# A change to a kernel

A Trainium2 kernel in Tile. Each change is traced through the code before it is run; then its result is given, and at the end why.

## The inputs

From the reference program:

~~~python
D_MODEL = 1024
BATCH = 1
SEQ = 256
DEPTH = 2
D_CONV = D_MODEL
CONV_GROUPS = 8
SHORT_CONV_K = 3
D_RNN = D_MODEL
RNN_HEADS = 4
RNN_HEAD_DIM = D_RNN // RNN_HEADS
RNN_CONV_K = 4
LRU_C = 8.0
N_BRANCH = 2
D_FF = 2816
D_IN = 3 * D_CONV + 2 * D_RNN + N_BRANCH * D_MODEL
SPLITS = (D_CONV, 2 * D_CONV, 3 * D_CONV, 3 * D_CONV + D_RNN, 3 * D_CONV + 2 * D_RNN)
ALPHA = (2.0 * DEPTH) ** 0.25
BETA = (8.0 * DEPTH) ** -0.25
LN_EPS = 1e-5
kernel_name = "hybrid_shortconv_rglru_macaron_deepnorm"
_drawn_inputs = setup_inputs
def setup_inputs(seed: int = 0) -> dict:
    key = jax.random.key(seed)
    ks = jax.random.split(key, 20)
    f32 = jnp.float32
    nrm = lambda k, shape, scale: jax.random.normal(k, shape, f32) * scale
    x = jax.random.normal(ks[0], (BATCH, SEQ, D_MODEL), f32)
    w_in = nrm(ks[1], (DEPTH, D_MODEL, D_IN), D_MODEL ** -0.5)
    b_merge = nrm(ks[2], (DEPTH, N_BRANCH * D_MODEL), 0.1)
    sc_w = nrm(ks[3], (DEPTH, SHORT_CONV_K, D_CONV), SHORT_CONV_K ** -0.5)
    rc_w = nrm(ks[4], (DEPTH, RNN_CONV_K, D_RNN), RNN_CONV_K ** -0.5)
    rc_b = nrm(ks[5], (DEPTH, D_RNN), 0.02)
    rg_w = nrm(ks[6], (DEPTH, 2, RNN_HEADS, RNN_HEAD_DIM, RNN_HEAD_DIM), RNN_HEAD_DIM ** -0.5)
    rg_b = nrm(ks[7], (DEPTH, 2, D_RNN), 0.1)
    u = jax.random.uniform(ks[8], (DEPTH, D_RNN), f32, 0.9, 0.999)
    s_a = u ** (1.0 / LRU_C)
    a_param = jnp.log(s_a) - jnp.log1p(-s_a)
    w_out_conv = nrm(ks[9], (DEPTH, D_CONV, D_MODEL), D_CONV ** -0.5)
    w_out_rnn = nrm(ks[10], (DEPTH, D_RNN, D_MODEL), D_RNN ** -0.5)
    w_o = nrm(ks[11], (DEPTH, D_MODEL, D_MODEL), BETA * D_MODEL ** -0.5)
    ffn_w1 = nrm(ks[12], (DEPTH, 2, D_MODEL, 2 * D_FF), D_MODEL ** -0.5)
    ffn_w2 = nrm(ks[13], (DEPTH, 2, D_FF, D_MODEL), BETA * D_FF ** -0.5)
    ln_g = 1.0 + nrm(ks[14], (DEPTH, 3, D_MODEL), 0.02)
    ln_b = nrm(ks[15], (DEPTH, 3, D_MODEL), 0.02)
    return {"x": x, "w_in": w_in, "b_merge": b_merge, "sc_w": sc_w, "rc_w": rc_w,
            "rc_b": rc_b, "rg_w": rg_w, "rg_b": rg_b, "a_param": a_param,
            "w_out_conv": w_out_conv, "w_out_rnn": w_out_rnn, "w_o": w_o,
            "ffn_w1": ffn_w1, "ffn_w2": ffn_w2, "ln_g": ln_g, "ln_b": ln_b}
def setup_inputs(seed=0):
    import zlib
    import numpy as np
    out = dict(_drawn_inputs(seed))
    spreads = {}
    factors = {'b_merge': 5.035, 'rc_b': 3.927, 'rg_b': 8.0}
    for name, (base, spread) in spreads.items():
        noise = np.random.default_rng([zlib.crc32(name.encode()), seed]).standard_normal(out[name].shape)
        drawn = base * np.exp(spread * noise) if base else spread * noise
        out[name] = __import__('jax').numpy.asarray(drawn.astype(out[name].dtype))
    for name, factor in factors.items():
        out[name] = (out[name] * factor).astype(out[name].dtype)
    return out
~~~

## The kernel

This version passes the check below.

~~~python
import math
from contextlib import ExitStack, nullcontext
import concourse.bass as bass
import concourse.tile as tile
from concourse import mybir
from concourse.masks import make_identity
from concourse._compat import with_exitstack
F32 = mybir.dt.float32
F32R = mybir.dt.float32r
AF = mybir.ActivationFunctionType
ALU = mybir.AluOpType
P = 128
NBUF = 6
NRAW = 4
NSLOT = 14
LAG = 3
LOOK = 6
WARM = 8
NFILL = 2
AHEAD = 400
MIX = [
    (t.rstrip("0123"), int(t[-1]) if t[-1].isdigit() else 0)
    for t in (
        "c0 x0 v0 x1 x2 x3 rg0 c1 rg1 b0 v1 rg2 b1 rg3 sqrt c2 v2 b2 c3 v3 b3 lru0 gb0 lru1 "
        "wc0 wc1 wc2 lru2 wc3 ga0 ga1 lru3 ga2 ga3 y0 y1 y2 y3 gb1 gb2 gb3 wr0 wr1 wr2 wr3"
    ).split()
]
class Unit:
    def __init__(self, srcs, shape):
        self.srcs, self.shape = srcs, shape
@with_exitstack
def trunk_kernel(
    ctx: ExitStack,
    tc: tile.TileContext,
    x: bass.AP,
    w_in: bass.AP,
    b_merge: bass.AP,
    sc_w: bass.AP,
    rc_w: bass.AP,
    rc_b: bass.AP,
    rg_w: bass.AP,
    rg_b: bass.AP,
    a_param: bass.AP,
    w_out_conv: bass.AP,
    w_out_rnn: bass.AP,
    w_o: bass.AP,
    ffn_w1: bass.AP,
    ffn_w2: bass.AP,
    ln_g: bass.AP,
    ln_b: bass.AP,
    out: bass.AP,
):
    nc = tc.nc
    _, S, D = x.shape
    DEPTH = w_in.shape[0]
    DFF = ffn_w2.shape[2]
    NT = S // P
    KD = D // P
    KF = DFF // P
    NPF = KF // 2
    ALPHA = (2.0 * DEPTH) ** 0.25
    EPS = 1e-5
    GC = math.sqrt(2.0 / math.pi)
    NPAIR = KD // 2
    const = ctx.enter_context(tc.tile_pool(name="const", bufs=1))
    praw = ctx.enter_context(tc.tile_pool(name="praw", bufs=NRAW))
    phi = ctx.enter_context(tc.tile_pool(name="phi", bufs=NBUF))
    plo = ctx.enter_context(tc.tile_pool(name="plo", bufs=NBUF))
    act = ctx.enter_context(tc.tile_pool(name="act", bufs=NSLOT))
    small = ctx.enter_context(tc.tile_pool(name="small", bufs=4))
    pw = ctx.enter_context(tc.tile_pool(name="pw", bufs=8, space=bass.MemoryType.PSUM))
    def slot(name, dt=F32):
        return act.tile([P, 2, S], dt, tag="s", name=name)
    def bank(name):
        return pw.tile([P, 512], F32, tag="w", name=name)
    def f(ap):
        return ap.bitcast(F32)
    ident = const.tile([P, P], F32, name="ident")
    xtok = const.tile([P, NT, D], F32, name="xtok")
    xh = const.tile([P, KD, S], F32R, name="xh")
    xl = const.tile([P, KD, S], F32R, name="xl")
    yh = const.tile([P, KD * S + 128], F32R, name="yh")
    yl = const.tile([P, KD * S + 128], F32R, name="yl")
    gB = const.tile([P, D], F32, name="gB")
    bB = const.tile([P, D], F32, name="bB")
    NV = 13 * KD
    O_BM, O_SC, O_RC, O_RB, O_RG, O_A = 0, 2 * KD, 5 * KD, 9 * KD, 10 * KD, 12 * KD
    vec = const.tile([P, DEPTH, NV], F32, name="vec")
    hbm = const.tile([P, DEPTH, 2 * KD], F32, name="hbm")
    hrg = const.tile([P, DEPTH, 2 * KD], F32, name="hrg")
    sp2 = const.tile([P, DEPTH, KD], F32, name="sp2")
    tiny = const.tile([P, 1], F32, name="tiny")
    mhalf = const.tile([P, 1], F32, name="mhalf")
    def load_x(hh):
        for t in range(NT):
            cols = slice(hh * 512, (hh + 1) * 512)
            nc.sync.dma_start(out=xtok[:, t, cols], in_=x[0, t * P : (t + 1) * P, cols])
    rows = []
    def load_vectors():
        r = slot("rows")[:NV, :, :P]
        for src, o, n in (
            (b_merge, O_BM, 2 * KD),
            (sc_w.rearrange("l k d -> l (k d)"), O_SC, 3 * KD),
            (rc_w.rearrange("l k d -> l (k d)"), O_RC, 4 * KD),
            (rc_b, O_RB, KD),
            (rg_b.rearrange("l k d -> l (k d)"), O_RG, 2 * KD),
            (a_param, O_A, KD),
        ):
            nc.sync.dma_start(out=r[o : o + n], in_=src.rearrange("l (r p) -> r l p", p=P))
        rows.extend(r[:, l, :] for l in range(DEPTH))
    def vectors_pe():
        ps = bank("vps")
        for l in range(DEPTH):
            nc.tensor.transpose(ps[:, l * NV : (l + 1) * NV], rows[l], ident[:NV, :NV])
        nc.scalar.copy(vec.rearrange("p l v -> p (l v)"), ps[:, : DEPTH * NV])
    def vectors_post():
        nc.vector.tensor_scalar_mul(hbm, vec[:, :, O_BM : O_BM + 2 * KD], 0.5)
        nc.vector.tensor_scalar_mul(hrg, vec[:, :, O_RG : O_RG + 2 * KD], 0.5)
        a = vec[:, :, O_A : O_A + KD]
        shp = [P, DEPTH, KD]
        t = {n: const.tile(shp, F32, name=f"sp_{n}") for n in ("na", "e", "base", "d", "q", "acc")}
        nc.vector.scalar_tensor_tensor(t["na"], a, -1.0, a, op0=ALU.mult, op1=ALU.min)
        nc.gpsimd.memset(t["base"], math.e)
        nc.gpsimd.tensor_tensor(t["e"], t["base"], t["na"], op=ALU.pow)
        nc.vector.tensor_scalar_add(t["d"], t["e"], 2.0)
        nc.vector.reciprocal(t["d"], t["d"])
        nc.vector.tensor_mul(t["d"], t["d"], t["e"])
        nc.vector.tensor_mul(t["q"], t["d"], t["d"])
        nc.vector.tensor_scalar_mul(t["acc"], t["q"], 1.0 / 19)
        for n in (17, 15, 13, 11, 9, 7, 5, 3):
            nc.vector.scalar_tensor_tensor(
                t["acc"], t["acc"], 1.0 / n, t["q"], op0=ALU.add, op1=ALU.mult
            )
        nc.vector.scalar_tensor_tensor(t["acc"], t["acc"], 1.0, t["d"], op0=ALU.add, op1=ALU.mult)
        nc.vector.tensor_scalar(t["na"], a, -1.0, 0.0, op0=ALU.mult, op1=ALU.max)
        nc.vector.scalar_tensor_tensor(
            t["na"], t["acc"], 2.0, t["na"], op0=ALU.mult, op1=ALU.add
        )
        nc.vector.tensor_scalar_mul(sp2, t["na"], 2.0)
    units = []
    last_mm = [None]
    gate = [None, 0]
    def unit(srcs, shape):
        units.append(Unit(srcs, shape))
        return units[-1]
    def unit_a(w, c0):
        return unit([(0, w[:, c0 : c0 + 256].rearrange("(k p) c -> p k c", p=P))], (KD, 256))
    def unit_b(w, q):
        return unit([(0, w[q * 256 : (q + 1) * 256, :].rearrange("(k p) c -> p k c", p=P))], (2, D))
    def unit_half(parts, h):
        n = 512 // len(parts)
        srcs = []
        for i, (w, c0) in enumerate(parts):
            s = w[h * 512 : (h + 1) * 512, c0 : c0 + n].rearrange("(k p) c -> p k c", p=P)
            srcs.append((i * n, s))
        return unit(srcs, (4, 512))
    def load_unit(u, parts=1):
        u.raw = praw.tile([P, 2048], F32, tag="raw", name="raw")
        u.hi = phi.tile([P, 2048], F32R, tag="hi", name="hi")
        u.lo = plo.tile([P, 2048], F32R, tag="lo", name="lo")
        view = lambda t: t.rearrange("p (a b) -> p a b", b=u.shape[-1])
        u.h, u.l = view(u.hi), view(u.lo)
        n = u.shape[0] // parts
        for i in range(parts):
            ks = slice(i * n, (i + 1) * n)
            for c0, src in u.srcs:
                u.load = nc.sync.dma_start(out=view(u.raw)[:, ks, c0 : c0 + src.shape[-1]], in_=src[:, ks])
    def high(u, i=0, parts=1, copy=None):
        part = slice(i * 2048 // parts, (i + 1) * 2048 // parts)
        (copy or nc.scalar.copy)(u.hi[:, part], u.raw[:, part])
    def low(u, i=0, parts=1):
        part = slice(i * 2048 // parts, (i + 1) * 2048 // parts)
        with tc.issue_after(gate[0]) if gate[1] else nullcontext():
            nc.vector.tensor_sub(u.lo[:, part], u.raw[:, part], f(u.hi[:, part]))
        gate[1] = max(gate[1] - 1, 0)
    def emit_unit(u):
        load_unit(u)
        high(u)
        low(u)
    def mm(ps, lhs, rhs, first, last):
        last_mm[0] = nc.tensor.matmul(ps, lhs, rhs, start=first, stop=last).ins
        return last_mm[0]
    def mm_cols(ps, u, c, xs, first=True, last=True):
        for k, ah, al in xs:
            mm(ps, u.h[:, k, c : c + P], ah, first and k == xs[0][0], False)
        for k, ah, al in xs:
            mm(ps, u.h[:, k, c : c + P], al, False, False)
        for k, ah, al in xs:
            mm(ps, u.l[:, k, c : c + P], ah, False, last and k == xs[-1][0])
    def row(t, k, n, shift=0):
        return t[:, shift + k * S : shift + (k + n) * S]
    def split(name, v, j=NPAIR, shift=0):
        if j < NPAIR:
            h, lo = (row(t, 2 * j, 2, shift).rearrange("p (a b) -> p a b", b=S) for t in (yh, yl))
        else:
            h, lo = slot(name + "h", F32R), slot(name + "l", F32R)
        nc.scalar.copy(h, v)
        nc.vector.tensor_sub(lo, v, f(h))
        return h, lo
    steps = []
    def step(pe=None, post=None, free=0, need=()):
        steps.append((pe, post, free, need))
    def x_pairs():
        return [(k, xh[:, k, :], xl[:, k, :]) for k in range(KD)]
    def warm_up(n):
        ps = bank("warm")
        for i in range(n):
            nc.tensor.matmul(ps, warm[:, :P], warm, start=True, stop=True)
    def turn(t, hh):
        ps = bank("xT")
        for i in range(4):
            c = 4 * hh + i
            nc.tensor.transpose(ps[:, i * P : (i + 1) * P], xtok[:, t, c * P : (c + 1) * P], ident)
        v = ps.rearrange("p (k s) -> p k s", s=P)
        dh = xh[:, 4 * hh : 4 * hh + 4, t * P : (t + 1) * P]
        dl = xl[:, 4 * hh : 4 * hh + 4, t * P : (t + 1) * P]
        nc.scalar.copy(dh, v)
        return dl, v, dh
    def rest(dl, v, dh):
        return nc.vector.tensor_sub(dl, v, f(dh))
    def transpose_x(t, hh):
        return rest(*turn(t, hh))
    def load_gb(l, n, behind):
        with tc.issue_after(behind.load.ins):
            nc.sync.dma_start(out=gB, in_=ln_g[l, n : n + 1, :].broadcast_to([P, D]))
            nc.sync.dma_start(out=bB, in_=ln_b[l, n : n + 1, :].broadcast_to([P, D]))
    def layer_norm(t, acc, c, last):
        st = small.tile([P, len(acc), 6], F32, tag="st", name="st")
        mv = small.tile([P, 2], F32, tag="mv", name="mv")
        rs = small.tile([P, 1], F32, tag="rs", name="rs")
        z = xtok[:, t, :]
        for i, (c0, n, ps) in enumerate(acc):
            zc = z[:, c0 : c0 + n]
            nc.vector.scalar_tensor_tensor(zc, ps, c, zc, op0=ALU.mult, op1=ALU.add)
            nc.vector.bn_stats(st[:, i, :], zc)
        nc.vector.bn_aggr(mv, st)
        nc.vector.tensor_scalar_add(rs, mv[:, 1:2], EPS)
        nc.gpsimd.tensor_tensor(rs, rs, mhalf, op=ALU.pow)
        for hh in range(2):
            s_ = slice(hh * 512, (hh + 1) * 512)
            nc.vector.scalar_tensor_tensor(z[:, s_], z[:, s_], mv[:, 0:1], gB[:, s_], op0=ALU.subtract, op1=ALU.mult)
            nc.vector.scalar_tensor_tensor(z[:, s_], z[:, s_], rs, bB[:, s_], op0=ALU.mult, op1=ALU.add)
            if last:
                nc.sync.dma_start(out=out[0, t * P : (t + 1) * P, s_], in_=z[:, s_])
            elif t == 0:
                transpose_x(t, hh)
    def form_b(us, stat, c, l, n, last):
        Q = len(us)
        cuts = [[(0, 512), (512, 512)] for _ in range(NT)]
        if last:
            cuts[NT - 1] = [(0, 512), (512, 256), (768, 256)]
        acc = {}
        def pe(q, t, i):
            c0, n_ = cuts[t][i]
            if q == 0:
                acc[t, i] = bank("acc")[:, :n_]
            for kk in range(2):
                sh, sl = stat(q, kk, t)
                wh, wl = us[q].h[:, kk, c0 : c0 + n_], us[q].l[:, kk, c0 : c0 + n_]
                mm(acc[t, i], sh, wh, q == 0 and kk == 0, False)
                mm(acc[t, i], sl, wh, False, False)
                mm(acc[t, i], sh, wl, False, q == Q - 1 and kk == 1)
        for q in range(Q - LAG):
            step(lambda q=q: [pe(q, t, i) for t in range(NT) for i in range(len(cuts[t]))],
                 (lambda: load_gb(l, n, us[0])) if q == 0 else None, 1, [us[q]])
        for t in range(NT):
            for i in range(len(cuts[t])):
                for q in range(Q - LAG, Q):
                    free = int(last and t == NT - 1 and i == len(cuts[t]) - 1)
                    step(lambda q=q, t=t, i=i: pe(q, t, i), None, free, [us[q]])
            def norm(t=t):
                with tc.high_priority(offset=AHEAD):
                    layer_norm(t, [(*cuts[t][i], acc[t, i]) for i in range(len(cuts[t]))], c, last)
            step(None, norm)
    def filler(us, post, tokens_first):
        ps, behind = {}, [None]
        nb = len(us) // 2
        def pe(t, b, h, lo_=0, hi_=3):
            if h == 0 and lo_ == 0:
                ps[t, b] = bank("fill")
            u, p_, o = us[2 * b + h], ps[t, b], t * P
            ks = [4 * h + kk for kk in range(4)]
            for n, (x_, w_) in list(enumerate(((xh, u.h), (xl, u.h), (xh, u.l))))[lo_:hi_]:
                for kk, k in enumerate(ks):
                    ins = mm(p_, x_[:, k, o : o + P], w_[:, kk, :], n == 0 and k == 0, n == 2 and k == KD - 1)
            behind[0] = ins
        def turn_second():
            with tc.high_priority(offset=AHEAD), tc.issue_after(behind[0]):
                transpose_x(1, 0)
                gate[:] = [transpose_x(1, 1).ins, LAG]
        def opening():
            for t in range(NT):
                ps[t, 0] = bank("fill")
            def go(h, i, act, w, last=False):
                for t in range(NT):
                    for kk in (2 * i, 2 * i + 1):
                        k = 4 * h + kk
                        first = act is xh and w is us[0].h and k == 0
                        mm(ps[t, 0], act[:, k, t * P : (t + 1) * P], w[:, kk, :], first, last and k == KD - 1)
            with tc.manual_schedule(engines={nc.tensor.engine, nc.scalar.engine, nc.vector.engine}):
                warm_up(WARM)
                xs = [turn(t, 0) for t in range(NT)]
                warm_up(WARM // 2 - 1)
                rest(*xs[0])
                for h in range(2):
                    u = us[h]
                    for i in range(2):
                        high(u, i, 2, nc.vector.tensor_copy if h + i == 0 else None)
                        go(h, i, xh, u.h)
                        if h + i == 0:
                            rest(*xs[1])
                        if (h, i) == (0, 1):
                            xs = [turn(t, 1) for t in range(NT)]
                        if h == 1 and i == 0:
                            for x_ in xs:
                                rest(*x_)
                        low(u, i, 2)
                        go(h, i, xl, u.h)
                        go(h, i, xh, u.l, last=True)
        order = [(t, b, h) for t in range(NT) for b in range(nb) for h in range(2)]
        if not tokens_first:
            step(opening, lambda: [post(t, 0, ps[t, 0]) for t in range(NT)], 2, us[:2])
            order = [(t, b, h) for b in range(1, nb) for h in range(2) for t in range(NT)]
        for i, (t, b, h) in enumerate(order):
            if tokens_first and i == len(order) // 2 - 1:
                step(lambda t=t, b=b, h=h: pe(t, b, h, 0, 2))
                step(turn_second, None, LAG)
                step(lambda t=t, b=b, h=h: pe(t, b, h, 2, 3), lambda t=t, b=b: post(t, b, ps[t, b]), 0, [us[2 * b + h]])
                continue
            step(lambda t=t, b=b, h=h: pe(t, b, h), (lambda t=t, b=b: post(t, b, ps[t, b])) if h == 1 else None,
                 int(t == 1), [us[2 * b + h]])
        step(None, lambda: nc.scalar.mul(xtok, xtok, ALPHA))
    def ffn(l, i, n, last):
        w1, w2 = ffn_w1[l, i], ffn_w2[l, i]
        hs = {}
        opens = (l, i) == (0, 0)
        nfill = NFILL if opens else 1
        fill = [unit_half([(w1, 256 * b), (w1, DFF + 256 * b)], h) for b in range(nfill) for h in range(2)]
        ga, up = {}, {}
        for j in range(nfill, NPF):
            ga[j] = unit_a(w1, 256 * j)
            up[j] = unit_a(w1, DFF + 256 * j)
        us = [unit_b(w2, q) for q in range(NPF)]
        def swish(g, u, shape, name):
            v = slot(name)
            o = v.rearrange("p a b -> p (a b)")[:, : shape]
            nc.scalar.activation(o, g, AF.Tanh, scale=0.5)
            nc.vector.scalar_tensor_tensor(o, o, 1.0, g, op0=ALU.add, op1=ALU.mult)
            nc.vector.tensor_mul(o, o, u)
            return v
        tok = {}
        def post_fill(t, b, ps):
            tok[t, b] = swish(ps[:, 0:256], ps[:, 256:512], 256, "hf")
        filler(fill, post_fill, not opens)
        def fill_transposes(b):
            ps = bank("hT")
            h, lo = slot("h0h", F32R), slot("h0l", F32R)
            for t in range(NT):
                v = tok[t, b].rearrange("p a b -> p (a b)")
                for c in range(2):
                    with tc.issue_after(last_mm[0]):
                        nc.tensor.transpose(
                            ps[:, c * S + t * P : c * S + (t + 1) * P], v[:, c * P : (c + 1) * P], ident
                        )
            p3 = ps.rearrange("p (c s) -> p c s", s=S)
            nc.scalar.copy(h, p3)
            nc.vector.tensor_sub(lo, p3, f(h))
            hs[b] = h, lo
        banks = {}
        def pe(j, which, u):
            b = bank("gu")
            banks[j, which] = b
            for c in range(2):
                mm_cols(b[:, c * S : (c + 1) * S], u, c * P, x_pairs())
        def post(j):
            v = swish(banks[j, 0], banks[j, 1], 512, "hv")
            hs[j] = split("h", v, j - 5 if 5 <= j < 9 else NPAIR, 16)
        for j in range(nfill, NPF):
            step(lambda j=j: pe(j, 0, ga[j]), None, 1, [ga[j]])
            if 1 <= j - nfill <= nfill:
                step(lambda b=j - nfill - 1: fill_transposes(b))
            step(lambda j=j: pe(j, 1, up[j]), lambda j=j: post(j), 1, [up[j]])
        form_b(us, lambda q, kk, t: [v[:, kk, t * P : (t + 1) * P] for v in hs[q]], 0.25, l, n, last)
    def mixer(l, n):
        w = w_in[l]
        fill = [unit_half([(w, 3 * D)], h) for h in range(2)]
        cols = {"c": (w, D), "v": (w, 2 * D), "b": (w, 0), "x": (w, 3 * D), "y": (w, 4 * D), "ga": (w, 5 * D), "gb": (w, 6 * D),
                "wc": (w_out_conv[l], 0), "wr": (w_out_rnn[l], 0)}
        U = {}
        for key, j in MIX:
            if key in cols and (key, j) not in (("x", 0), ("x", 1)):
                U[key, j] = unit_a(cols[key][0], cols[key][1] + 256 * j)
            elif (key, j) == ("rg", 0):
                for g in range(2):
                    U["rg", g] = unit(
                        [(0, rg_w[l, g].rearrange("h (i p) j -> p (h i) j", p=P))], (2 * NPAIR, 256)
                    )
        us = [unit_b(w_o[l], q) for q in range(NPAIR)]
        V = lambda o, c: vec[:, l, o + c : o + c + 1]
        T = {}
        B = {}
        def post_fill(t, b, ps):
            T["xt", t, b] = slot("xt").rearrange("p a b -> p (a b)")
            nc.scalar.copy(T["xt", t, b], ps)
        filler(fill, post_fill, True)
        def x_transposes(j):
            B["x", j] = bank("x")
            for c in range(2):
                for t in range(NT):
                    o = (j % 2) * 256 + c * P
                    with tc.issue_after(last_mm[0]):
                        nc.tensor.transpose(
                            B["x", j][:, c * S + t * P : c * S + (t + 1) * P], T["xt", t, j // 2][:, o : o + P], ident
                        )
        def proj(key, j):
            b = bank(key)
            B[key, j] = b
            for c in range(2):
                mm_cols(b[:, c * S : (c + 1) * S], U[key, j], c * P, x_pairs())
        def ch(b, c):
            return b[:, c * S : (c + 1) * S]
        def post_x(j):
            ps, xc = B["x", j], slot("xc")
            for c in range(2):
                g = 2 * j + c
                nc.scalar.activation(
                    xc[:, c, :], ch(ps, c), AF.Identity, scale=V(O_RC + 3 * KD, g), bias=V(O_RB, g)
                )
                for d in (1, 2, 3):
                    nc.vector.scalar_tensor_tensor(
                        xc[:, c, d:], ch(ps, c)[:, : S - d], V(O_RC + (3 - d) * KD, g), xc[:, c, d:],
                        op0=ALU.mult, op1=ALU.add,
                    )
            T["xc", j] = xc
            with tc.high_priority(offset=AHEAD):
                T["xs", j] = split("xc", xc, j)
        def post_c(j):
            T["cs", j] = slot("cs")
            nc.scalar.copy(T["cs", j].rearrange("p a b -> p (a b)"), B["c", j])
        def post_v(j):
            cv, o = T["cs", j], slot("cvc")
            flat = cv.rearrange("p a b -> p (a b)")
            nc.vector.tensor_mul(flat, flat, B["v", j])
            for c in range(2):
                g = 2 * j + c
                nc.scalar.activation(o[:, c, :], cv[:, c, :], AF.Copy, scale=V(O_SC + 2 * KD, g))
                for d in (1, 2):
                    nc.vector.scalar_tensor_tensor(
                        o[:, c, d:], cv[:, c, : S - d], V(O_SC + (2 - d) * KD, g), o[:, c, d:],
                        op0=ALU.mult, op1=ALU.add,
                    )
            T["cvc", j] = o
        def post_b(j):
            o = T["cvc", j].rearrange("p a b -> p (a b)")
            nc.vector.tensor_mul(o, o, B["b", j])
            T["yc", j] = split("yc", T["cvc", j], j)
        def rg(g, hd):
            b = bank("rg")
            B["rg", g] = b
            h, lo = T["xs", hd]
            for c in range(2):
                mm_cols(ch(b, c), U["rg", g], c * P, [(2 * hd + i, h[:, i, :], lo[:, i, :]) for i in range(2)])
        def post_rg(hd):
            ti, s = slot("ti"), slot("s")
            for c in range(2):
                ck = 2 * hd + c
                nc.scalar.activation(
                    ti[:, c, :], ch(B["rg", 0], c), AF.Tanh, scale=0.5, bias=hrg[:, l, ck : ck + 1]
                )
            for c in range(2):
                ck = 2 * hd + c
                nc.scalar.activation(
                    s[:, c, :], ch(B["rg", 1], c), AF.Tanh, scale=0.5, bias=hrg[:, l, KD + ck : KD + ck + 1]
                )
            for c in range(2):
                ck = 2 * hd + c
                sp = sp2[:, l, ck : ck + 1]
                nc.scalar.activation(s[:, c, :], s[:, c, :], AF.Tanh, scale=sp, bias=sp)
            xc = T["xc", hd]
            nc.vector.scalar_tensor_tensor(xc, ti, 1.0, xc, op0=ALU.add, op1=ALU.mult)
            T["s", hd] = s
        def sqrt_all():
            for hd in range(NPAIR):
                T["y", hd] = slot("y")
                nc.scalar.activation(T["y", hd], T["s", hd], AF.Sqrt, bias=tiny)
        def lru(hd):
            s, y, e = T["s", hd], T["y", hd], T["xc", hd]
            d, q, a = slot("d"), slot("q"), slot("a")
            nc.scalar.activation(q, y, AF.Square)
            nc.vector.scalar_tensor_tensor(d, s, 1.0, y, op0=ALU.add, op1=ALU.mult)
            nc.vector.reciprocal(d, d)
            nc.vector.tensor_add(q, q, s)
            nc.vector.tensor_mul(q, q, d)
            nc.scalar.activation(a, q, AF.Square)
            nc.vector.scalar_tensor_tensor(a, s, 1.0, a, op0=ALU.add, op1=ALU.mult)
            nc.scalar.activation(a, a, AF.Copy, scale=-0.5, bias=1.0)
            nc.vector.tensor_mul(q, q, e)
            nc.vector.tensor_copy(q[:, :, 0:1], e[:, :, 0:1])
            for c in range(2):
                nc.vector.tensor_tensor_scan(d[:, c, :], a[:, c, :], q[:, c, :], 0.0, op0=ALU.mult, op1=ALU.add)
            T["h", hd] = d
        def post_y(j):
            ps, v = B["y", j], slot("gv")
            o = v.rearrange("p a b -> p (a b)")
            nc.scalar.activation(o, ps, AF.Square)
            nc.scalar.activation(o, o, AF.Copy, scale=0.044715, bias=1.0)
            nc.vector.tensor_mul(o, o, ps)
            nc.scalar.activation(o, o, AF.Tanh, scale=GC)
            nc.vector.scalar_tensor_tensor(o, o, 1.0, ps, op0=ALU.add, op1=ALU.mult)
            nc.vector.tensor_mul(v, v, T["h", j])
            T["yr", j] = split("yr", v, j)
        def gate(key, j, o):
            t = slot(key)
            for c in range(2):
                ck = o + 2 * j + c
                nc.scalar.activation(
                    t[:, c, :], ch(B[key, j], c), AF.Tanh, scale=0.5, bias=hbm[:, l, ck : ck + 1]
                )
            T[key, j] = t
        def out_proj(key, src, j):
            b = bank(key)
            B[key, j] = b
            xs = [(k, row(yh, k, 1), row(yl, k, 1)) for k in range(KD)]
            for c in range(2):
                for part in (xs,) if src == "yc" else (xs[: KD - 2], xs[KD - 2 :]):
                    mm_cols(ch(b, c), U[key, j], c * P, part, part[0][0] == 0, part[-1][0] == KD - 1)
        def post_wc(j):
            T["ya", j] = slot("ya")
            nc.scalar.copy(T["ya", j].rearrange("p a b -> p (a b)"), B["wc", j])
        def post_ga(j):
            gate("ga", j, 0)
            y = T["ya", j]
            nc.vector.scalar_tensor_tensor(y, T["ga", j], 1.0, y, op0=ALU.add, op1=ALU.mult)
        def post_gb(j):
            gate("gb", j, KD)
        def post_wr(j):
            m = T["gb", j]
            t = m.rearrange("p a b -> p (a b)")
            nc.vector.scalar_tensor_tensor(t, t, 1.0, B["wr", j], op0=ALU.add, op1=ALU.mult)
            nc.vector.scalar_tensor_tensor(m, m, 0.25, T["ya", j], op0=ALU.mult, op1=ALU.add)
            T["m", j] = split("m", m)
        post = {"x": post_x, "c": post_c, "v": post_v, "b": post_b, "rg": post_rg, "y": post_y, "wc": post_wc,
                "ga": post_ga, "gb": post_gb, "wr": post_wr}
        for key, j in MIX:
            after = lambda key=key, j=j: post[key](j)
            if key == "sqrt":
                step(None, sqrt_all)
            elif key == "lru":
                step(None, lambda j=j: lru(j))
            elif key == "x" and j < 2:
                step(lambda j=j: x_transposes(j), after)
            elif key == "rg":
                step(lambda j=j: (rg(0, j), rg(1, j)), after, 2 * int(j == NPAIR - 1), [U["rg", 0], U["rg", 1]])
            elif key in ("wc", "wr"):
                src = {"wc": "yc", "wr": "yr"}[key]
                step(lambda key=key, j=j, src=src: out_proj(key, src, j), after, 1, [U[key, j]])
            else:
                step(lambda key=key, j=j: proj(key, j), after, 1, [U[key, j]])
        form_b(us, lambda q, kk, t: [v[:, kk, t * P : (t + 1) * P] for v in T["m", q]], 0.5, l, n, False)
    for l in range(DEPTH):
        ffn(l, 0, 0, False)
        mixer(l, 1)
        ffn(l, 1, 2, l == DEPTH - 1)
    nc.scalar.preload_act_table(AF.Tanh)
    make_identity(nc, ident)
    warm = act.tile([P, 2 * S], F32R, tag="s", name="warm")
    nc.vector.memset(f(warm), 1.0)
    nc.vector.memset(tiny, 1e-30)
    nc.vector.memset(mhalf, -0.5)
    for hh in range(2):
        load_x(hh)
        load_unit(units[hh], 2)
    done, freed = 2, 0
    for i, (pe, post, free, need) in enumerate(steps):
        while i and done < min(len(units), freed + LOOK):
            emit_unit(units[done])
            done += 1
            if done == 4:
                load_vectors()
        if pe:
            pe()
        if post:
            post()
        freed += free
        if i == 2:
            vectors_pe()
            vectors_post()
_INS = ["x", "w_in", "b_merge", "sc_w", "rc_w", "rc_b", "rg_w", "rg_b", "a_param",
        "w_out_conv", "w_out_rnn", "w_o", "ffn_w1", "ffn_w2", "ln_g", "ln_b"]
_OUTS = [((1, 256, 1024), "float32")]
def kernel(**inputs):
    import numpy as _np
    import concourse.bacc as _bacc
    import concourse.tile as _tile
    from concourse import mybir as _mybir
    from concourse.bass_utils import run_bass_kernel_spmd as _run
    nc = _bacc.Bacc("TRN2", target_bir_lowering=False, num_devices=1)
    arrays, args = {}, []
    for name in _INS:
        a = _np.ascontiguousarray(inputs[name])
        arrays[f"in_{name}_dram"] = a
        args.append(nc.dram_tensor(f"in_{name}_dram", a.shape, _mybir.dt.from_np(a.dtype), kind="ExternalInput").ap())
    for i, (shape, dtype) in enumerate(_OUTS):
        dt = _mybir.dt.from_np(_np.dtype(dtype))
        args.append(nc.dram_tensor(f"out_{i}_dram", shape, dt, kind="ExternalOutput").ap())
    with _tile.TileContext(nc) as tc:
        trunk_kernel(tc, *args)
    r = _run(nc, [arrays], core_ids=[0])
    got = tuple(r.results[0][f"out_{i}_dram"] for i in range(len(_OUTS)))
    return got[0]
~~~

## The check

Each version is built for the chip and then run in the instruction-level simulator with its race detector on. The run must end, and the outputs must be finite and agree with the reference within bounds. A version can fail by a data race, a semaphore race, a deadlock, NaN or inf, wrong values, a read of memory that it has not written, or a refusal by the build. The simulator fills memory that was never written with NaN and refuses most reads of bytes that still belong to an earlier tile. Tile gives a tile its slot at its first write; tiles of one tag take their slots in the order in which the code first writes them, while other ready work may be reordered; a deadlock over slots is found when the kernel is built. The race detector takes semaphore waits and drains, with what follows from them, as order. Queue order serves between TensorE's matmuls and transposes, except in the row-tile case below; on another engine it does not order a compute instruction's write after an earlier compute instruction's read, whatever the distance. It also counts as data races, when nothing orders them, two engines on one PSUM bank and 32-partition quadrant, reads included; two matmuls from different row tiles of one tiling mode into one bank and quadrant; and two Pool instructions in which different Q7 cores both read or both write the same 16 partitions, the cores being counted from each operand's start partition. A wait on an engine's compute instruction covers its earlier compute instructions. Most reads of SBUF or PSUM bytes last written under another tensor's name are refused, padding included.

## Change 1, to the kernel above

~~~diff
--- before.py
+++ after.py
@@ -13,6 +13,8 @@
 NBUF = 6
 NRAW = 4
 NSLOT = 14
+PAD = 0
+OFF = 0
 LAG = 3
 LOOK = 6
 WARM = 8
@@ -21,13 +23,13 @@
 MIX = [
     (t.rstrip("0123"), int(t[-1]) if t[-1].isdigit() else 0)
     for t in (
-        "c0 x0 v0 x1 x2 x3 rg0 c1 rg1 b0 v1 rg2 b1 rg3 sqrt c2 v2 b2 c3 v3 b3 lru0 gb0 lru1 "
-        "wc0 wc1 wc2 lru2 wc3 ga0 ga1 lru3 ga2 ga3 y0 y1 y2 y3 gb1 gb2 gb3 wr0 wr1 wr2 wr3"
+        "c0 x0 x1 v0 x2 x3 rg0 c1 rg1 b0 v1 rg2 b1 rg3 sqrt c2 v2 b2 c3 v3 b3 lru0 lru1 "
+        "wc0 wc1 wc2 lru2 wc3 ga0 ga1 lru3 ga2 ga3 y0 y1 y2 y3 gb2 gb3 gb0 gb1 wr0 wr1 wr2 wr3"
     ).split()
 ]
 class Unit:
     def __init__(self, srcs, shape):
-        self.srcs, self.shape = srcs, shape
+        self.srcs, self.shape, self.off = srcs, shape, 0
 @with_exitstack
 def trunk_kernel(
     ctx: ExitStack,
@@ -153,11 +155,13 @@
         for i, (w, c0) in enumerate(parts):
             s = w[h * 512 : (h + 1) * 512, c0 : c0 + n].rearrange("(k p) c -> p k c", p=P)
             srcs.append((i * n, s))
-        return unit(srcs, (4, 512))
+        u = unit(srcs, (4, 512))
+        u.off = OFF
+        return u
     def load_unit(u, parts=1):
         u.raw = praw.tile([P, 2048], F32, tag="raw", name="raw")
-        u.hi = phi.tile([P, 2048], F32R, tag="hi", name="hi")
-        u.lo = plo.tile([P, 2048], F32R, tag="lo", name="lo")
+        u.hi = phi.tile([P, 2048 + PAD], F32R, tag="hi", name="hi")[:, u.off : u.off + 2048]
+        u.lo = plo.tile([P, 2048 + PAD], F32R, tag="lo", name="lo")[:, u.off : u.off + 2048]
         view = lambda t: t.rearrange("p (a b) -> p a b", b=u.shape[-1])
         u.h, u.l = view(u.hi), view(u.lo)
         n = u.shape[0] // parts
@@ -244,7 +248,7 @@
                 nc.sync.dma_start(out=out[0, t * P : (t + 1) * P, s_], in_=z[:, s_])
             elif t == 0:
                 transpose_x(t, hh)
-    def form_b(us, stat, c, l, n, last):
+    def form_b(us, stat, c, l, n, last, between=None):
         Q = len(us)
         cuts = [[(0, 512), (512, 512)] for _ in range(NT)]
         if last:
@@ -263,6 +267,8 @@
         for q in range(Q - LAG):
             step(lambda q=q: [pe(q, t, i) for t in range(NT) for i in range(len(cuts[t]))],
                  (lambda: load_gb(l, n, us[0])) if q == 0 else None, 1, [us[q]])
+            if q == 1 and between:
+                step(between)
         for t in range(NT):
             for i in range(len(cuts[t])):
                 for q in range(Q - LAG, Q):
@@ -340,7 +346,8 @@
         for j in range(nfill, NPF):
             ga[j] = unit_a(w1, 256 * j)
             up[j] = unit_a(w1, DFF + 256 * j)
-        us = [unit_b(w2, q) for q in range(NPF)]
+        qs = list(range(nfill, NPF - LAG)) + list(range(nfill)) + list(range(NPF - LAG, NPF))
+        us = [unit_b(w2, q) for q in qs]
         def swish(g, u, shape, name):
             v = slot(name)
             o = v.rearrange("p a b -> p (a b)")[:, : shape]
@@ -377,18 +384,19 @@
             hs[j] = split("h", v, j - 5 if 5 <= j < 9 else NPAIR, 16)
         for j in range(nfill, NPF):
             step(lambda j=j: pe(j, 0, ga[j]), None, 1, [ga[j]])
-            if 1 <= j - nfill <= nfill:
-                step(lambda b=j - nfill - 1: fill_transposes(b))
             step(lambda j=j: pe(j, 1, up[j]), lambda j=j: post(j), 1, [up[j]])
-        form_b(us, lambda q, kk, t: [v[:, kk, t * P : (t + 1) * P] for v in hs[q]], 0.25, l, n, last)
+        def first_blocks():
+            for b in range(nfill):
+                fill_transposes(b)
+        form_b(us, lambda q, kk, t: [v[:, kk, t * P : (t + 1) * P] for v in hs[qs[q]]], 0.25, l, n, last, first_blocks)
     def mixer(l, n):
         w = w_in[l]
-        fill = [unit_half([(w, 3 * D)], h) for h in range(2)]
+        fill = [unit_half([(w, 6 * D)], h) for h in range(2)]
         cols = {"c": (w, D), "v": (w, 2 * D), "b": (w, 0), "x": (w, 3 * D), "y": (w, 4 * D), "ga": (w, 5 * D), "gb": (w, 6 * D),
                 "wc": (w_out_conv[l], 0), "wr": (w_out_rnn[l], 0)}
         U = {}
         for key, j in MIX:
-            if key in cols and (key, j) not in (("x", 0), ("x", 1)):
+            if key in cols and (key, j) not in (("gb", 0), ("gb", 1)):
                 U[key, j] = unit_a(cols[key][0], cols[key][1] + 256 * j)
             elif (key, j) == ("rg", 0):
                 for g in range(2):
@@ -400,17 +408,17 @@
         T = {}
         B = {}
         def post_fill(t, b, ps):
-            T["xt", t, b] = slot("xt").rearrange("p a b -> p (a b)")
-            nc.scalar.copy(T["xt", t, b], ps)
+            T["gt", t] = slot("gt").rearrange("p a b -> p (a b)")
+            nc.scalar.copy(T["gt", t], ps)
         filler(fill, post_fill, True)
-        def x_transposes(j):
-            B["x", j] = bank("x")
+        def gb_transposes(j):
+            B["gb", j] = bank("gb")
             for c in range(2):
                 for t in range(NT):
                     o = (j % 2) * 256 + c * P
                     with tc.issue_after(last_mm[0]):
                         nc.tensor.transpose(
-                            B["x", j][:, c * S + t * P : c * S + (t + 1) * P], T["xt", t, j // 2][:, o : o + P], ident
+                            B["gb", j][:, c * S + t * P : c * S + (t + 1) * P], T["gt", t][:, o : o + P], ident
                         )
         def proj(key, j):
             b = bank(key)
@@ -547,8 +555,8 @@
                 step(None, sqrt_all)
             elif key == "lru":
                 step(None, lambda j=j: lru(j))
-            elif key == "x" and j < 2:
-                step(lambda j=j: x_transposes(j), after)
+            elif key == "gb" and j < 2:
+                step(lambda j=j: gb_transposes(j), after)
             elif key == "rg":
                 step(lambda j=j: (rg(0, j), rg(1, j)), after, 2 * int(j == NPAIR - 1), [U["rg", 0], U["rg", 1]])
             elif key in ("wc", "wr"):
@@ -576,7 +584,8 @@
             emit_unit(units[done])
             done += 1
             if done == 4:
-                load_vectors()
+                with tc.high_priority(offset=AHEAD), tc.issue_after(units[3].load.ins):
+                    load_vectors()
         if pe:
             pe()
         if post:
~~~

### Trace

1. The hunks, in order.
- Constants: `PAD = 0` and `OFF = 0`, new names for the weight tiles.
- `MIX`: x0 and x1 become adjacent, gb0 moves from after lru0 to after gb3, and gb1 follows it.
- `Unit` gains `off`; `unit_half` sets it to `OFF`.
- `load_unit` slices tiles `hi` and `lo` of width `2048 + PAD`.
- `form_b` takes `between` and places it as a step after q == 1.
- `ffn`: w2 units are ordered by `qs`, `fill_transposes` moves into `first_blocks`, and the stationary lookup becomes `hs[qs[q]]`.
- `mixer`: the filler computes gb columns (`6 * D`) instead of x columns; the exclusion in `U` becomes gb0 and gb1; tiles `gt` replace `xt` (tag "s"); `gb_transposes` replaces `x_transposes` (tag "w").
- Step dispatch now tests `gb` with j < 2.
- `load_vectors` runs at high priority behind `units[3].load.ins`.

2. PAD and OFF. With both 0, the slice `[:, 0 : 2048]` covers the whole tile. `view`, `high` and `low` see the same shape as before. The sizes of phi and plo do not change. Closed.

3. `form_b` order. DFF = 2816 gives KF = 22 and NPF = 11. With nfill = 2, `qs` = 2,3,4,5,6,7,0,1,8,9,10. With nfill = 1 it is 1..7,0,8,9,10. Both have 11 distinct entries. `us[q]` comes from `unit_b(w2, qs[q])`, whose rows match `hs[qs[q]]`. The start flag is at `q == 0 and kk == 0` and the stop flag at Q - 1, by position. Sums over all blocks are unchanged apart from order. `first_blocks` is placed after position 1, while blocks 0 and 1 are read first at position 6 (or block 0 at position 7). `hs[0]` is therefore set when `stat` is called. In `first_blocks`, bank `hT` is its own tile beside four acc banks, so no start flag meets another group's bank.

4. Slots in the first ffn. Is there a cycle around j = 10? Live tiles are tok 4, h2, h3, h4 as pairs = 6, and h9's pair = 2, making 12. Then come `hv` 13, `hh` 14 and `hl` 15. The fifteenth waits for a release. h2's only readers are the matmuls of form_b position 0, which need w2 unit 0 and acc banks, and neither needs `hl` of block 10. Bank order puts acc after both gu banks of j = 10; those banks are written by matmuls that need xh, xl and the weight tiles of `ga[10]` and `up[10]`, none of which needs `hl` of block 10. Position 0 can run and frees two slots. In the earlier code hs[0] and hs[1] held 4 slots where tok now does, and q = 0 freed two. Then `first_blocks` sees tok 4, h4 2, h9 and h10 4 = 10. Two tok tiles leave before the pair for b = 0 makes 10 again, and two more leave before the pair for b = 1 makes 10 once more. Closed without a cycle.

5. `load_vectors`. `u.load` is the return of `dma_start`, and `load_gb` already uses `.load.ins`. At i = 1, done climbs from 2, and at done == 4 units[3] has just been emitted, so the attribute exists. `vectors_pe` runs at i == 2, later in code order than the row DMAs. Closed.

6. Filler in the mixer. `fill` is two half units of w columns 6D..6D+511, so the result is gb for channels 0..511, that is j = 0 and 1. `gb_transposes(j)` reads `T["gt", t]` at o = (j % 2) * 256 + c * 128, giving 0, 128, 256 and 384. It fills bank columns c * 256 + t * 128, the layout that `gate` reads through `ch(B[key, j], c)`. `U["x", 0]` and `U["x", 1]` now exist, since the exclusion names gb; the dispatch sends x0 and x1 to `proj`. Values are right.

7. The yh and yl rows. xs_j and yc_j share rows 2j and 2j+1. rg0 reads xs0 before b0 writes yc0, rg1 before b1, rg2 before b2, rg3 before b3. No order among these changed. Closed.

8. Slots in the mixer: `act` has `bufs=NSLOT`, 14, all under tag "s". Who keeps the two `gt` tiles? They are written by `post_fill` and last read by `gb_transposes(1)`, near the end of MIX. Trips in the new order, counting live tiles:
- fill: gt0, gt1 → 2.
- c0: cs0 → 3. x0: xc0 → 4 (its split goes to yh and yl). x1: xc1 → 5.
- v0: cvc0 → 6, then cs0 leaves → 5.
- x2, x3: xc2, xc3 → 7.
- rg0: ti and s0 → 9, ti leaves → 8.
- c1: 9. rg1: 11, then 10. b0: cvc0 leaves → 9. v1: 10, cs1 leaves → 9.
- rg2: 11, then 10. b1: cvc1 leaves → 9. rg3: 11, then 10.

After rg3 the live set is gt0, gt1, xc0..3 and s0..3 = 10.

9. sqrt: `T["y", hd] = slot("y")` for hd 0..3 → 14, every slot taken. The next first write in code order is c2: `T["cs", j] = slot("cs")` with `nc.scalar.copy`, a fifteenth tile. Can any of the 14 leave before it?
- xc, s and y are last read in `lru`. lru0 starts with `nc.scalar.activation(q, y, AF.Square)`, a first write of q. The ops on s and y write d, then q and a. Reading xc0 for the last time happens in `tensor_mul(q, q, e)` and the `tensor_copy` into q. q and d are tiles of tag "s" first written after cs2 in code order, and one tag is served in that order. So none of the twelve can leave before cs2 has its slot.
- gt0 and gt1 leave only after `gb_transposes(1)`.

10. Could the gb transposes run early, as other ready work may? Each is under `tc.issue_after(last_mm[0])`, where `last_mm[0]` for gb0 is the last matmul of proj gb3. That matmul writes a bank of tag "w", with 8 banks served in code order. After c2 the banks are c2, v2, b2, c3, v3, b3, wc0, wc1 and so on, with gb3 far behind. Bank c2 is freed only by the copy into cs2. Bank v2 is freed by `nc.vector.tensor_mul(flat, flat, B["v", j])` on cs2, and b2 by an op on cvc2, so none of these leave without cs2. The banks run out before gb3 (wc0 itself also reads yc2 and yc3, which derive from cs2 and cs3). gb3 cannot be reached, and the cycle closes: cs2 waits on gt or on lru, and both wait on cs2.

11. Cross-check against the passing code. There the two `xt` tiles leave after x0 and x1, so the state after sqrt is xc 4 + s 4 + y 4 = 12. c2 makes 13 and v2 makes 14, then cs2 and cvc2 leave → 12; c3 and v3 repeat this. In lru0, q is 13 and d is 14; y0 leaves after d's op and a takes its slot. The old peak was exactly 14, so the count agrees with NSLOT. Two tiles held through that stretch exceed it.

12. The remaining tail: gb2 and gb3 before gb0 and gb1 write distinct `T` keys and `post_wr` reads all four later, so nothing more is found there.

13. Weighing: the arithmetic, row reuse, form_b reorder and vector load all hold. The slot cycle at c2 after sqrt, in the first mixer, does not depend on timing, since all fourteen holders need either a later slot of the same tag or a transpose pinned behind gb3. The forecast is that the build finds a deadlock over the slots of tag "s".

Verdict before the run: it deadlocks (chance of passing: 3 in 100).

### Result

The version deadlocked.

~~~text
DeadlockException: Deadlock detected!
Tile cs_2735 (needed by I-2736, InstTensorCopy from kernel.py::447) is waiting for a slot of tag 's' of pool 'act' (bufs=14); all of that tag's slots are held by gt_1864, gt_1897, s_2317, s_2409, s_2565, s_2658, xc_2012, xc_2078, xc_2207, xc_2273, y_2678, y_2680, y_2682, y_2684.
Tile hi_3124 (needed by I-3127, InstTensorCopy from kernel.py::174) is waiting for a slot of tag 'hi' (without tag= or offset=, a tile's tag is its name) of pool 'phi' (bufs=6); all of that tag's slots are held by hi_2738, hi_2801, hi_2859, hi_2916, hi_2979, hi_3037.
Tile wc_3186 (needed by I-3187, InstMatmult from kernel.py::185) is waiting for a slot of tag 'w' of pool 'pw' (bufs=8); all of that tag's slots are held by b_2806, b_2984, c_2686, c_2864, v_2743, v_2921, wc_3072, wc_3129.
Tile raw_3368 (needed by I-3371, InstDMACopy from kernel.py::171) is waiting for a slot of tag 'raw' (without tag= or offset=, a tile's tag is its name) of pool 'praw' (bufs=4); all of that tag's slots are held by raw_3123, raw_3180, raw_3237, raw_3309.
If the tiles on a line above must be live at the same time, raise bufs= for their tag or give some of them another tag.
  line 615, in kernel: with _tile.TileContext(nc) as tc:
~~~

## Trying a fix

Steps 8 to 10 found it: cs_2735 needs a fifteenth slot of tag 's' (bufs=14) while gt_1864 and gt_1897 sit beside four xc, s and y each. The repair can house gt elsewhere; gB, 1024 columns, is idle between the two layer norms.

~~~diff
--- before.py
+++ after.py
@@ -409,5 +409,5 @@
         B = {}
         def post_fill(t, b, ps):
-            T["gt", t] = slot("gt").rearrange("p a b -> p (a b)")
+            T["gt", t] = gB[:, t * 512 : (t + 1) * 512]
             nc.scalar.copy(T["gt", t], ps)
         filler(fill, post_fill, True)
~~~

Without gt, twelve slots remain taken after sqrt, and cs2 and cvc2 make fourteen; lru0 fits as before. No SBUF is added. The new risk is gB's reuse: post_fill must follow the previous norm's reads, and load_gb must follow gb_transposes(1). Both orders match program order, so Tile adds the waits; load_gb also stays behind us[0].load, after the gb2 and gb3 weight loads. A later hidden fault is the main doubt. Chance of passing: 88 in 100.

The patched version passed the check.

The pass confirms that twelve live tiles after sqrt leave room for cs2 and cvc2, and that gB's reuse keeps the values right; the patched version was not run on a chip. The patch cures the fault and keeps the late gb transposes. It gives up some freedom: the mixer's load into gB now waits for gb_transposes(1). The hunks around PAD and OFF ran here with both at 0, where the slices cover the whole tiles.

## Why change 1 failed

The deciding rule comes from the statement of the check: tiles of one tag are first written in code order. No tile of `lru` can therefore pass cs2, although `lru` would free the slots that cs2 needs. Before the change, the two `xt` tiles left after x0 and x1, ahead of sqrt, and the peak was fourteen at v2.

On a chip. The build stops while the instructions are being ordered, so no program exists and nothing reaches a chip.

The trace in hindsight. The trace's forecast was right. Steps 8 to 10 decided it and they hold; the full banks settle step 10's doubt about early transposes. Step 3 is false in one count: "beside four acc banks" fails for the last ffn, where `cuts[NT - 1]` has three entries, giving five; with hT that is six of eight banks, so its conclusion stands. Step 11's counts hold. The deadlock said nothing about the values in steps 6 and 7; the pass of the patched version bears them out.

To carry over. When a change keeps tiles of a shared tag alive until a later consumer, recount live slots at every first write in code order across that stretch, and check whether the late consumer is pinned behind work that itself needs the waiting tile. A constant tile that is idle over the same stretch can hold the data without a new slot.
